# A change to a kernel

A Trainium2 kernel in Tile. Each change is traced through the code before it is run; then its result is given, and at the end why.

## The inputs

From the reference program:

~~~python
D_MODEL = 2048
BATCH = 1
SEQ = 512
DEPTH = 1
ML_HEADS = 8
ML_QK_DIM = D_MODEL // 2 // ML_HEADS
ML_V_DIM = D_MODEL // ML_HEADS
ML_QK_WIDTH = ML_HEADS * ML_QK_DIM
ML_WIDTH = ML_HEADS * ML_V_DIM
GATE_SOFTCAP = 15.0
DN_HEADS = 16
DN_HEAD_DIM = D_MODEL // DN_HEADS
DN_WIDTH = DN_HEADS * DN_HEAD_DIM
CONV_WIDTH = 4
CHUNK = 64
NORM_EPS = 1e-6
IN_SIZES = (ML_QK_WIDTH, ML_QK_WIDTH, ML_WIDTH, ML_WIDTH, ML_WIDTH, ML_HEADS, ML_HEADS,
            3 * DN_WIDTH, DN_WIDTH, DN_HEADS, DN_HEADS,
            D_MODEL, D_MODEL)
IN_DIM = sum(IN_SIZES)
OUT_DIM = ML_WIDTH + DN_WIDTH
kernel_name = "hybrid_mlstm_gdn_gated_merge"
_drawn_inputs = setup_inputs
def setup_inputs(seed: int = 0) -> dict:
    key = jax.random.key(seed)
    ks = jax.random.split(key, 13)
    x = jax.random.normal(ks[0], (BATCH, SEQ, D_MODEL), jnp.float32)
    norm_w = 1.0 + 0.05 * jax.random.normal(ks[1], (DEPTH, D_MODEL), jnp.float32)
    w_in = jax.random.normal(ks[2], (DEPTH, D_MODEL, IN_DIM), jnp.float32) * D_MODEL ** -0.5
    ml_i_bias = 0.1 * jax.random.normal(ks[3], (DEPTH, ML_HEADS), jnp.float32)
    ml_f_bias = 3.0 + 0.5 * jax.random.normal(ks[4], (DEPTH, ML_HEADS), jnp.float32)
    ml_norm_w = 1.0 + 0.05 * jax.random.normal(ks[5], (DEPTH, ML_WIDTH), jnp.float32)
    dn_conv_w = jax.random.normal(ks[6], (DEPTH, CONV_WIDTH, 3 * DN_WIDTH), jnp.float32) * CONV_WIDTH ** -0.5
    dn_a_log = jnp.log(jax.random.uniform(ks[7], (DEPTH, DN_HEADS), jnp.float32, 1.0, 16.0))
    dt = jnp.exp(jax.random.uniform(ks[8], (DEPTH, DN_HEADS), jnp.float32,
                                    math.log(1e-3), math.log(1e-1)))
    dn_dt_bias = dt + jnp.log(-jnp.expm1(-dt))
    dn_norm_w = 1.0 + 0.05 * jax.random.normal(ks[9], (DEPTH, DN_HEAD_DIM), jnp.float32)
    w_out = jax.random.normal(ks[10], (DEPTH, OUT_DIM, D_MODEL), jnp.float32) * OUT_DIM ** -0.5
    final_norm_w = 1.0 + 0.05 * jax.random.normal(ks[11], (D_MODEL,), jnp.float32)
    return {"x": x, "norm_w": norm_w, "w_in": w_in, "ml_i_bias": ml_i_bias,
            "ml_f_bias": ml_f_bias, "ml_norm_w": ml_norm_w, "dn_conv_w": dn_conv_w,
            "dn_a_log": dn_a_log, "dn_dt_bias": dn_dt_bias, "dn_norm_w": dn_norm_w,
            "w_out": w_out, "final_norm_w": final_norm_w}
def setup_inputs(seed=0):
    import zlib
    import numpy as np
    out = dict(_drawn_inputs(seed))
    spreads = {}
    factors = {'ml_i_bias': 64.0, 'ml_norm_w': 8.0, 'dn_norm_w': 4.613}
    for name, (base, spread) in spreads.items():
        noise = np.random.default_rng([zlib.crc32(name.encode()), seed]).standard_normal(out[name].shape)
        drawn = base * np.exp(spread * noise) if base else spread * noise
        out[name] = __import__('jax').numpy.asarray(drawn.astype(out[name].dtype))
    for name, factor in factors.items():
        out[name] = (out[name] * factor).astype(out[name].dtype)
    return out
~~~

## The kernel

This version passes the check below. Parts that the changes do not touch are left out, as marked.

~~~python
from contextlib import ExitStack
import concourse.bass as bass
import concourse.tile as tile
from concourse import mybir
from concourse.masks import make_identity
from concourse._compat import with_exitstack
F32 = mybir.dt.float32
F32R = mybir.dt.float32r
AF = mybir.ActivationFunctionType
ALU = mybir.AluOpType
PSUM = bass.MemoryType.PSUM
DRAM = bass.MemoryType.DRAM
P = 128
S = 512
NC = S // P
D = 2048
KT = D // P
# ... lines 18 to 28 left out
KH = KT // 2
# ... lines 30 to 34 left out
MLH, DNH = 8, 16
ML_Q, ML_K, ML_V, ML_O, ML_Z = 0, 1024, 2048, 4096, 6144
# ... lines 37 to 45 left out
SEVEN = ([("z", ML_Z + c, ML_O + c) for c in range(0, D, NO)]
# ... lines 47 to 67 left out
):
    nc = tc.nc
    ctx.enter_context(tc.manual_schedule(engines={mybir.EngineType.PE}))
    V, A, G, T = nc.vector, nc.scalar, nc.gpsimd, nc.tensor
    cp = ctx.enter_context(tc.tile_pool(name="cp", bufs=1))
    wp = ctx.enter_context(tc.tile_pool(name="wp", bufs=4))
    dr = ctx.enter_context(tc.tile_pool(name="dr", bufs=1, space=DRAM))
    rows_d = dr.tile([49, S], F32, tag="rows", name="rows_d")
    h_d = dr.tile([KT, 16, BS, 4, BS], F32, tag="hd", name="h_d")
    dm_d = dr.tile([DNH + MLH, P, S], F32, tag="dmd", name="dm_d")
# ... lines 78 to 97 left out
    def load_params(tp):
# ... lines 99 to 108 left out
        for ap, n in ((ml_i_bias, MLH), (ml_f_bias, MLH), (dn_a_log, DNH), (dn_dt_bias, DNH)):
            nc.sync.dma_start(bia[:, o:o + n], ap.partition_broadcast(P))
            o += n
        return crs, nr
    def turn_taps(crs, nr, psp, rr):
# ... lines 114 to 119 left out
        nc.sync.dma_start(rows_d[32, :].rearrange("(c t) -> c t", t=P), rr)
        V.tensor_copy(convc, pt[:, 0:192])
        V.tensor_scalar(out=normc[:, 16:32], in0=pt[:, 192:208], scalar1=0.125, scalar2=None, op0=ALU.mult)
        V.tensor_scalar(out=normc[:, 32:33], in0=pt[:, 208:209], scalar1=0.25, scalar2=None, op0=ALU.mult)
# ... lines 124 to 127 left out
        newest["V"] = V.tensor_tensor(out=lo, in0=src, in1=hi.bitcast(F32), op=ALU.subtract).ins
    def behind(eng):
        return tc.issue_after(newest[eng])
# ... lines 131 to 187 left out
    def start(gen, wait=0, by=None):
        active.append([gen, clock["t"] + wait, held["by"] if by is None else by])
# ... lines 190 to 206 left out
    suh, sul = (sap.tile([P, KH, 3, HP], F32R, tag=f"su{n}", name=f"su{n}") for n in "hl")
    pss = ctx.enter_context(ExitStack())
    psj = pss.enter_context(tc.tile_pool(name="psj", bufs=3, space=PSUM))
    psw = pss.enter_context(tc.tile_pool(name="psw", bufs=3, space=PSUM))
    pso = pss.enter_context(tc.tile_pool(name="pso", bufs=2, space=PSUM))
    JB, WB, OB = (psj, "pj"), (psw, "wk"), (pso, "o")
    def proj_cm(col0, before=None, evens=False):
# ... lines 214 to 273 left out
        V.tensor_tensor(out=rs, in0=ss[:, :, 0], in1=ss[:, :, 1], op=ALU.add)
        V.tensor_scalar(out=rs, in0=rs, scalar1=1.0 / D, scalar2=EPS, op0=ALU.mult, op1=ALU.add)
        G.tensor_tensor(out=rs, in0=rs, in1=mhalf, op=ALU.pow)
        V.tensor_scalar(out=rsh, in0=rs, scalar1=0.5, scalar2=None, op0=ALU.mult)
        V.tensor_scalar(out=rsq, in0=rs, scalar1=float(P) ** -0.5, scalar2=None, op0=ALU.mult)
    def make_u(kt):
# ... lines 280 to 283 left out
        done["A"] = A.activation(uh[:, kt, :], pt, AF.Copy, scale=normc[:, kt:kt + 1]).ins
        done["V"] = V.scalar_tensor_tensor(out=ul[:, kt, :], in0=pt, scalar=normc[:, kt:kt + 1],
                                           in1=uh[:, kt, :].bitcast(F32), op0=ALU.mult, op1=ALU.subtract).ins
    UA = 2
    WGAT = (2, 4, 6, 8)
    split_next()
    make_u(0)
    make_u(1)
    pgr = psw.tile([P, S], F32, tag="wk", name="pgr")
    def gate_products(kt):
        T.matmul(pgr[0:112, :], wgp[:, kt, :], uh[:, kt, :], start=(kt == 0), stop=False, skip_group_check=True)
        T.matmul(pgr[0:48, :], wgh[:, kt, :], ul[:, kt, :], start=False, stop=(kt == KT - 1), skip_group_check=True)
    def first_block(kt):
        if kt in WGAT:
            q = slice(4 * WGAT.index(kt), 4 * WGAT.index(kt) + 4)
            rows = slice(q.start * P, q.stop * P)
            for at, col, n in ((0, ML_I, 16), (16, DN_B, 32)):
                with behind("S"):
                    nc.sync.dma_start(wg[:, q, at:at + n], w_in[rows, col:col + n].rearrange("(k p) n -> p k n", p=P))
        if kt == 9:
            with behind("S"):
                taps.extend(load_params(p0))
        if kt == 12:
            with tc.issue_after(done["A"]):
                split_hi(wgh, wg)
            with tc.issue_after(done["V"]):
                split_lo(wgl, wg, wgh)
        if 3 <= kt < 3 + 2 * NC:
            square_x((kt - 3) // 2, (kt - 3) % 2)
        if kt == 3 + 2 * NC:
            token_factors()
        if kt == 14:
            turn_taps(*taps, psw, rr)
        if kt + UA < KT:
            make_u(kt + UA)
        if kt >= GLAG:
            gate_products(kt - GLAG)
    def spill(ps, o, scale, last=False):
        def away(t, to):
            G.tensor_tensor(out=t, in0=t, in1=rsrow["at"], op=ALU.mult)
            G.dma_start(to, t)
            yield 1
        for j in range(2):
            t = wp.tile([P, S], F32, tag="wr" if last else "tg", name="qk0", bufs=NRAW if last else 3)
            with urgent():
                A.mul(t, ps[j], scale)
            start(away(t, qk_d[o + j]), 3 if rsrow else 6)
    rsrow = {}
    ps = proj_cm(ML_Q, before=first_block)
    for kt in range(KT - GLAG, KT):
        gate_products(kt)
    gr0 = wp.tile([112, S], F32, tag="tg", name="gr0", bufs=3)
    A.copy(gr0, pgr[0:112, :])
    spill(ps, 0, float(P) ** -0.5)
    p0s.close()
    sbs = ExitStack()
    sbp = sbs.enter_context(tc.tile_pool(name="sbp", bufs=1))
    s4h, s4l = (sbp.tile([P, KH, HP], F32R, tag=f"s4{n}", name=f"s4{n}") for n in "hl")
    X = sbp.tile([P, 2, 2, NO], F32, tag="X", name="X")
    rsrow["at"] = sbp.tile([P, 2, NO], F32, tag="w2h", name="rsrow", bufs=2)[:, 0, :]
    G.dma_start(rsrow["at"], rows_d[32, :].partition_broadcast(P))
    U1, C22 = ([X[:, q, t, :] for t in range(2)] for q in range(2))
    t2_d = dr.tile([2, KH, P, NO], F32, tag="t2d", name="t2_d")
    us_d = dr.tile([KT, 2, P, S], F32, tag="usd", name="us_d")
    def u_sums():
        uf, sf = X[:, 0, :, :], X[:, 1, :, :].rearrange("p a (b n) -> p (a b) n", n=HP)
        a11, a21, a12, a22 = uf[:, 0, 0:HP], uf[:, 0, HP:S], uf[:, 1, 0:HP], uf[:, 1, HP:S]
        for i in range(KH):
            with behind("V"):
                V.tensor_tensor(out=uf, in0=uh[:, 2 * i:2 * i + 2, :].bitcast(F32),
                                in1=ul[:, 2 * i:2 * i + 2, :].bitcast(F32), op=ALU.add)
                V.tensor_tensor(out=sf[:, 0], in0=a21, in1=a22, op=ALU.add)
                V.tensor_tensor(out=sf[:, 1], in0=sf[:, 0], in1=a11, op=ALU.subtract)
                V.tensor_tensor(out=sf[:, 2], in0=a11, in1=a21, op=ALU.subtract)
                V.tensor_tensor(out=sf[:, 3], in0=a12, in1=sf[:, 1], op=ALU.subtract)
            yield 3
            for hi, lo, src in ((suh[:, i], sul[:, i], sf[:, 0:3]), (s4h[:, i], s4l[:, i], sf[:, 3])):
                with behind("A"):
                    A.copy(hi, src)
                with behind("V"):
                    V.tensor_tensor(out=lo, in0=src, in1=hi.bitcast(F32), op=ALU.subtract)
            yield 2
    acol = cp.tile([P, NC, MLH], F32, tag="acol", name="acol")
    emcol = cp.tile([P, NC, MLH], F32, tag="emcol", name="emcol")
# ... lines 368 to 373 stand in the diff
            return rows[i // 3][0:n, i % 3, :]
        pgt = psw.tile([P, NC, 112], F32, tag="wk", name="pgt")
        for c in range(NC):
            T.transpose(pgt[:, c, :], gr0[:, c * P:(c + 1) * P], ident[0:112, 0:112])
        sml = sbp.tile([P, 2, NO], F32, tag="t13", name="sml").rearrange("p a n -> p (a n)")[:, 0:240 * NC]
        sml = sml.rearrange("p (i c n) -> p i c n", c=NC, n=24)
        gt = row(P, 8)[:, 0:48 * NC].rearrange("p (c n) -> p c n", n=48)
        V.tensor_copy(gt, pgt[:, :, 0:48])
        V.tensor_tensor(out=gt, in0=gt, in1=pgt[:, :, 64:112], op=ALU.add)
        V.tensor_tensor(out=gt, in0=gt, in1=rs.unsqueeze(2).to_broadcast([P, NC, 48]), op=ALU.mult)
        tb = sml[:, 0, :, 0:16]
        A.activation(tb, gt[:, :, 16:32], AF.Tanh, scale=0.5)
        V.tensor_scalar(out=beta, in0=tb, scalar1=0.5, scalar2=0.5, op0=ALU.mult, op1=ALU.add)
        cf = sml[:, 1, :, 0:16]
        V.tensor_tensor(out=cf, in0=gt[:, :, 0:16], in1=bia[:, 0:16].unsqueeze(1).to_broadcast([P, NC, 16]), op=ALU.add)
        A.activation(cf, cf, AF.Tanh, scale=1.0 / CAP)
        y, e, z, z2, sr, sp = (sml[:, i] for i in range(2, 8))
        V.tensor_scalar(out=y[:, :, 0:8], in0=cf[:, :, 8:16], scalar1=-CAP, scalar2=None, op0=ALU.mult)
        V.tensor_tensor(out=y[:, :, 8:24], in0=gt[:, :, 32:48], in1=bia[:, 32:48].unsqueeze(1).to_broadcast([P, NC, 16]), op=ALU.add)
        V.tensor_scalar(out=cf[:, :, 0:8], in0=cf[:, :, 0:8], scalar1=CAP, scalar2=None, op0=ALU.mult)
        V.scalar_tensor_tensor(out=e, in0=y, scalar=-1.0, in1=y, op0=ALU.mult, op1=ALU.max)
        A.activation(e, e, AF.Exp, scale=-1.0)
        V.tensor_scalar(out=z, in0=e, scalar1=2.0, scalar2=None, op0=ALU.add)
        V.reciprocal(z, z)
        V.tensor_tensor(out=z, in0=z, in1=e, op=ALU.mult)
        V.tensor_tensor(out=z2, in0=z, in1=z, op=ALU.mult)
        V.tensor_scalar(out=sr, in0=z2, scalar1=2.0 / 17.0, scalar2=2.0 / 15.0, op0=ALU.mult, op1=ALU.add)
        for n in (13, 11, 9, 7, 5, 3, 1):
            V.tensor_tensor(out=sr, in0=sr, in1=z2, op=ALU.mult)
            V.tensor_scalar(out=sr, in0=sr, scalar1=2.0 / n, scalar2=None, op0=ALU.add)
        V.tensor_tensor(out=sr, in0=sr, in1=z, op=ALU.mult)
        V.scalar_tensor_tensor(out=sp, in0=y, scalar=0.0, in1=sr, op0=ALU.max, op1=ALU.add)
        V.tensor_scalar(out=sp[:, :, 0:8], in0=sp[:, :, 0:8], scalar1=-1.0, scalar2=None, op0=ALU.mult)
        ea = sml[:, 8, 0, 0:16]
        A.activation(ea, bia[:, 16:32], AF.Exp)
        V.scalar_tensor_tensor(out=sp[:, :, 8:24], in0=sp[:, :, 8:24], scalar=-1.0,
                               in1=ea.unsqueeze(1).to_broadcast([P, NC, 16]), op0=ALU.mult, op1=ALU.mult)
        yield 23
        pri = psw.tile([P, S], F32, tag="wk", name="pri")
        prf = psw.tile([P, S], F32, tag="wk", name="prf")
        prg = pso.tile([P, S], F32, tag="o", name="prg")
        for c in range(NC):
            tsl = slice(c * P, (c + 1) * P)
            T.transpose(pri[0:MLH, tsl], cf[:, c, 0:8], ident)
            T.transpose(prf[0:MLH, tsl], sp[:, c, 0:8], ident)
            T.transpose(prg[0:DNH, tsl], sp[:, c, 8:24], ident)
        ir, fr, gr, msk = row(MLH, 0), row(MLH, 1), row(DNH, 2), row(DNH, 3)
        A.copy(ir, pri[0:MLH, :])
        V.tensor_copy(fr, prf[0:MLH, :])
        V.tensor_copy(gr, prg[0:DNH, :])
        G.memset(msk, 1.0)
        G.memset(msk.rearrange("p (c t) -> p c t", t=P)[:, :, 0:1], 0.0)
        br, mr, gam = row(MLH, 4), row(MLH, 5), row(DNH, 6)
        V.tensor_tensor_scan(out=gam, data0=msk, data1=gr, initial=0.0, op0=ALU.mult, op1=ALU.add)
        nc.scalar.dma_start(rows_d[16:32, :], gam)
        A.activation(gr, gam, AF.Exp)
        nc.scalar.dma_start(rows_d[33:49, :], gr)
        V.tensor_tensor_scan(out=br, data0=msk[0:MLH, :], data1=fr, initial=0.0, op0=ALU.mult, op1=ALU.add)
        V.tensor_tensor_scan(out=mr, data0=fr, data1=ir, initial=0.0, op0=ALU.add, op1=ALU.max)
        iw, ar, nr, er = row(MLH, 7), ir, br, mr
        V.tensor_tensor(out=ar, in0=ir, in1=br, op=ALU.subtract)
        V.tensor_tensor(out=nr, in0=br, in1=mr, op=ALU.subtract)
        A.activation(iw[:, 0:P], nr[:, 0:P], AF.Exp)
        for c in range(1, NC):
            A.activation(iw[:, c * P:(c + 1) * P], nr[:, c * P:(c + 1) * P], AF.Exp, bias=mr[:, c * P - 1:c * P])
        A.activation(er, mr, AF.Exp, scale=-1.0)
        nc.scalar.dma_start(rows_d[0:8, :], nr)
        nc.scalar.dma_start(rows_d[8:16, :], iw)
        yield 12
        pc = psw.tile([P, NC, 32], F32, tag="wk", name="pc")
        for c in range(NC):
            tsl = slice(c * P, (c + 1) * P)
            T.transpose(pc[:, c, 16:32], gam[:, tsl], ident[0:DNH, 0:DNH])
# ... lines 447 to 452 stand in the diff
        V.tensor_copy(emcol, pc[:, :, 8:16])
    def seven_stage(sbp, su, s4, X, t2_d, w_, k0, blocks, sinks, hook, queue, beside=()):
        suh, sul = su
        s4h, s4l = s4
        U1, C22 = ([X[:, q, t, :] for t in range(2)] for q in range(2))
        quads = [(kind, c1, c2, b, g, i) for b, (kind, c1, c2) in enumerate(blocks)
                 for g in "AB" for i in range(KH)]
        rawq, partq, sums = [], {}, {}
        def quad_parts():
            _, c1, c2, b, g, i = quads[len(rawq)]
            r = sbp.tile([P, 3, NO], F32, tag="wr3", name="wr3", bufs=3)
            k1, k2 = (slice((k0 + 2 * i + n) * P, (k0 + 2 * i + n + 1) * P) for n in range(2))
            if g == "A":
                src = (w_[k1, c1:c1 + NO], w_[k1, c2:c2 + NO], w_[k2, c2:c2 + NO])
            else:
                src = (w_[k2, c1:c1 + NO], w_[k2, c2:c2 + NO], t2_d[b % 2, i])
            rawq.append(r)
            return [(r[:, n, :], src[n]) for n in range(3)]
        def load_quad():
            if len(rawq) == len(quads):
                return
            with tc.high_priority(offset=2 * PRIO):
                for to, src in quad_parts():
                    newest["S"] = nc.sync.dma_start(to, src).ins
        def split(src, wide):
            if wide:
                hi, lo = (sbp.tile([P, 2, NO], F32R, tag=f"w2{n}", name=f"w{n}", bufs=2) for n in "hl")
            else:
                hi, lo = (wp.tile([P, 1, NO], F32R, tag=f"w{n}", name=f"w{n}", bufs=NSPL) for n in "hl")
            split_hi(hi, src)
            split_lo(lo, src, hi)
            return [(hi[:, n, :], lo[:, n, :]) for n in range(2 if wide else 1)]
        def first_sums(r):
            ts = wp.tile([P, 1, NO], F32, tag="tg", name="ts", bufs=3)
            t13 = sbp.tile([P, 2, NO], F32, tag="t13", name="t13")
            V.tensor_tensor(out=t13, in0=r[:, 1:3, :], in1=r[:, 0:2, :], op=ALU.subtract)
            V.tensor_tensor(out=ts[:, 0, :], in0=r[:, 2, :], in1=t13[:, 0, :], op=ALU.subtract)
            return ts, t13
        def prep_sums(q):
            if q >= len(quads) or q in partq:
                return
            _, c1, c2, b, g, i = quads[q]
            r = rawq[q]
            with tc.high_priority(offset=2 * PRIO):
                if g == "A":
                    ts, t13 = sums.pop(q) if q in sums else first_sums(r)
                    p_ = split(ts, False)
                    queue.dma_start(t2_d[b % 2, i], ts[:, 0, :])
                    partq[q] = (p_ + split(r[:, 0:1, :], False), t13)
                else:
                    ts = wp.tile([P, 1, NO], F32, tag="tg", name="ts", bufs=3)
                    with behind("V"):
                        V.tensor_tensor(out=ts[:, 0, :], in0=r[:, 0, :], in1=r[:, 2, :], op=ALU.subtract)
                    partq[q] = (split(ts, False), r[:, 0:2, :])
        def prep_pair(q):
            if q < len(quads):
                p_, pair = partq[q]
                with tc.high_priority(offset=2 * PRIO):
                    w2 = split(pair, True)
                partq[q] = p_ + w2 if quads[q][4] == "A" else w2 + p_
        JW, OO = ((psj, "pj"), (psw, "wk")), ((pso, "o"),) * 2
        def half2(t):
            return slice(HP + t.start, HP + t.stop)
        LHS = {"A": (lambda i, t: (suh[:, i, 1, t], sul[:, i, 1, t]),
                     lambda i, t: (uh[:, 2 * i, t], ul[:, 2 * i, t]),
                     lambda i, t: (suh[:, i, 0, t], sul[:, i, 0, t]),
                     lambda i, t: (suh[:, i, 2, t], sul[:, i, 2, t])),
               "B": (lambda i, t: (uh[:, 2 * i + 1, t], ul[:, 2 * i + 1, t]),
                     lambda i, t: (s4h[:, i, t], s4l[:, i, t]),
                     lambda i, t: (uh[:, 2 * i + 1, half2(t)], ul[:, 2 * i + 1, half2(t)]))}
        def copy1(t, p1):
            with urgent(3):
                A.copy(U1[t], p1)
        def seven(n0, kind, c1, c2):
            m6, m1, m5, m7 = ([pool.tile([P, NO], F32, tag=t, name="ps") for pool, t in banks_] for banks_ in (OO, JW, JW, JW))
            ends = {"A": (lambda t: copy1(t, m6[t]), lambda t: add(U1[t], U1[t], m1[t]),
                          lambda t: add(C22[t], U1[t], m5[t]), lambda t: add(C22[t], C22[t], m7[t])),
                    "B": sinks[kind](c1, c2, m1, m5, m7, n0 + 2 * KH >= len(quads))}
            def product(n, m):
                g, i = "AB"[n // KH], n % KH
                ps = ((m6, m1, m5, m7) if g == "A" else (m1, m5, m7))[m]
                hi, lo = partq[n0 + n][m]
                for t in range(2):
                    ah, al = LHS[g][m](i, slice(t * P, (t + 1) * P))
                    T.matmul(ps[t], ah, hi, start=(g == "A" and i == 0), stop=False, skip_group_check=True)
                    T.matmul(ps[t], ah, lo, start=False, stop=False, skip_group_check=True)
                    T.matmul(ps[t], al, hi, start=False, stop=(i == KH - 1), skip_group_check=True)
                    if i == KH - 1:
                        ends[g][m](t)
                tick()
# ... lines 543 to 549 stand in the diff
                load_quad()
                for m in range(4 if n < KH else 3):
                    if n == N - 3 and m == 2:
                        prep_sums(n0 + N - 1)
                        prep_pair(n0 + N - 1)
                    product(n, m)
            load_quad()
            last = n0 + N == len(quads)
            for n, m in ((N - 2, 0), (N - 2, 1), (N - 1, 0), (N - 1, 1), (N - 2, 2), (N - 1, 2)):
                if (n, m) == (N - 2, 1):
                    prep_sums(n0 + N)
                if (n, m) == (N - 1, 0):
                    prep_pair(n0 + N)
                    load_quad()
                if last and (n, m) == (N - 1, 1):
                    hook()
                product(n, m)
        def lead(apart=False):
            for _ in range(3):
                if apart:
                    for to, src in quad_parts():
                        with behind("S"):
                            nc.sync.dma_start(to, src)
                        yield 2
                else:
                    load_quad()
                    yield 2
            if apart:
                with behind("V"):
                    sums[0] = first_sums(rawq[0])
                yield 4
            prep_sums(0)
            if apart:
                yield 1
            prep_pair(0)
            yield 1
        return lead, seven
    def add(x, a, b):
        with urgent(3):
            V.tensor_tensor(out=x, in0=a, in1=b, op=ALU.add)
    def spare(last):
        return wp.tile([P, NO], F32, tag="tg" if last else "wr", name="to", bufs=3 if last else NRAW)
    def sink_flat(dst, func, scale):
        def sink(c1, c2, m1, m5, m7, last):
            def out_(ps, c, col):
                o = spare(last)
                with urgent(3):
                    A.activation(o, ps, func, scale=scale[:, c:c + 1])
                nc.scalar.dma_start(dst(c, col), o)
            def late(x_, c, col):
                with behind("A"):
                    A.activation(x_, x_, func, scale=scale[:, c:c + 1])
                    nc.scalar.dma_start(dst(c, col), x_)
                yield 1
            def end5(t):
                add(m5[t], U1[t], m5[t])
                out_(m5[t], t, c2)
                start(late(C22[t], 2 + t, c2), 1)
            def end7(t):
                add(U1[t], U1[t], m7[t])
                start(late(U1[t], 2 + t, c1), 2)
            return (lambda t: out_(m1[t], t, c1)), end5, end7
        return sink
    def sink_z(c1, c2, m1, m5, m7, last):
        col = c1 - ML_Z
        zs, os_ = {}, {}
        def end1(t):
            zs[t] = spare(False)
            with urgent(3):
                A.mul(zs[t], m1[t], rs[:, t:t + 1])
        def end5(t):
            add(m5[t], U1[t], m5[t])
            os_[t] = spare(False)
            with urgent(3):
                A.activation(os_[t], m5[t], AF.Tanh, scale=rsh[:, t:t + 1])
            start(late(zs[t], os_[t], t), 5 + 5 * t)
        def late(z, o, c):
            th = spare(True)
            with behind("A"):
                if c > 1:
                    A.mul(z, z, rs[:, c:c + 1])
                    A.activation(o, o, AF.Tanh, scale=rsh[:, c:c + 1])
                A.activation(th, z, AF.Tanh, scale=0.5)
# ... lines 633 to 644 left out
    def sink_s(c1, c2, m1, m5, m7, last):
        def late(z, c, col):
            th = spare(True)
            with behind("A"):
                if c > 1:
                    A.mul(z, z, rs[:, c:c + 1])
                A.activation(th, z, AF.Tanh, scale=0.5)
# ... lines 652 to 656 left out
        def out_(ps, t, col, wait):
            z = spare(False)
            with urgent(3):
                A.mul(z, ps, rs[:, t:t + 1])
            start(late(z, t, col), wait + 4 * t)
        def end5(t):
            add(m5[t], U1[t], m5[t])
            out_(m5[t], t, c2, 5)
        def end7(t):
            add(U1[t], U1[t], m7[t])
            start(late(U1[t], 2 + t, c1), 12 + 4 * t)
            start(late(C22[t], 2 + t, c2), 14 + 4 * t)
        return (lambda t: out_(m1[t], t, c1, 4)), end5, end7
    def sink_q(c1, c2, m1, m5, m7, last):
        def place(o, c, a):
            to = qt_d[a * 4:(a + 1) * 4].rearrange("h (j r) (n a c) -> r (h j) n a c", r=BS, n=NC, c=BS)
            ov = o.rearrange("p (m c) -> p m c", c=BS)
            for b in range(4):
                G.dma_start(to[:, :, c, b, :], ov[b * BS:(b + 1) * BS])
                if b % 2:
                    yield 1
        def turned(x_, c, a, scale):
            if scale is not None:
                with behind("A"):
                    A.mul(x_, x_, scale[:, c:c + 1])
            if a:
                with behind("A"):
                    nc.scalar.dma_start(k_d[c], x_)
            o = spare(False)
            with behind("V"):
                V.transpose(o, x_)
            yield 1
            yield from place(o, c, a)
        def end1(t):
            o = spare(False)
            with urgent(3):
                A.mul(m1[t], m1[t], rs[:, t:t + 1])
                V.transpose(o, m1[t])
            start(place(o, t, 0), 2 + 3 * t)
        def end5(t):
            add(m5[t], U1[t], m5[t])
            z = spare(False)
            with urgent(3):
                A.mul(z, m5[t], rsq[:, t:t + 1])
            start(turned(z, t, 1, None), 10 + 4 * t)
        def end7(t):
            add(U1[t], U1[t], m7[t])
            start(turned(U1[t], 2 + t, 0, rs), 16 + 3 * t)
            start(turned(C22[t], 2 + t, 1, rsq), 22 + 4 * t)
        return end1, end5, end7
    SINK = {"q": sink_q, "g": sink_flat(lambda c, col: tg_d[c, :, col - GATE:col - GATE + NO], AF.Tanh, rsh),
            "v": sink_flat(lambda c, col: v_d[c, :, col - ML_V:col - ML_V + NO], AF.Copy, rs),
            "z": sink_z, "s": sink_s}
    def scaled_u(k0):
        rr = wp.tile([P, S], F32, tag="wr", name="rr0", bufs=NRAW)
        with behind("S"):
            nc.sync.dma_start(rr, rows_d[32, :].partition_broadcast(P))
        yield 4
        for k in range(k0, k0 + 2):
            lo = wp.tile([P, S], F32R, tag="wr", name="ulo", bufs=NRAW)
            hi = wp.tile([P, S], F32R, tag="wr", name="uhi", bufs=NRAW)
            t = lo.bitcast(F32)
            with behind("V"):
                V.tensor_tensor(out=t, in0=uh[:, k, :].bitcast(F32), in1=ul[:, k, :].bitcast(F32), op=ALU.add)
            yield 1
            with behind("V"):
                V.tensor_tensor(out=t, in0=t, in1=rr, op=ALU.mult)
            with behind("A"):
                A.copy(hi, t)
            yield 1
            with behind("V"):
                V.tensor_tensor(out=lo, in0=t, in1=hi.bitcast(F32), op=ALU.subtract)
            with behind("A"):
                nc.scalar.dma_start(us_d[k, 0], hi.bitcast(F32))
            yield 2
            with behind("A"):
                nc.scalar.dma_start(us_d[k, 1], lo.bitcast(F32))
            yield 1
    def decay(n):
        mirror = n < DNH and n % 2
# ... lines 737 to 767 stand in the diff
                nc.sync.dma_start(to[:, k, :].bitcast(F32), us_d[k, n])
    def scaled_back():
        t = 0
        for at, k in sorted([(4 * i + 5, 2 * i) for i in range(KH)] + [(4 * KH + 3 * i + 5, 2 * i + 1) for i in range(KH - 2)]
                            + [(7 * KH + 2 + i, KT - 3 + 2 * i) for i in range(2)]):
            if at > t:
                yield at - t
                t = at
            put_u(k)
    ahead[-1] = scaled_back()
    def begin_mixers():
        limit[0] = nlast
        prepare(nfront - 1)
    lead, seven = seven_stage(sbp, (suh, sul), (s4h, s4l), X, t2_d, w_in, 0, SEVEN, SINK, begin_mixers, G, ahead)
    start(gates())
    start(u_sums(), 4)
    start(lead(), 36)
    for a, b in QK[1:]:
        spill(proj_cm((ML_Q, ML_K)[a] + b * NB), 2 * QKFIRST * a + 2 * b, 1.0 if a else float(P) ** -0.5, (a, b) == QK[-1])
    for b, blk in enumerate(SEVEN):
        seven(2 * KH * b, *blk)
    while active:
        tick()
    sbs.close()
    sas.close()
    wks, wkbs = ExitStack(), ctx.enter_context(ExitStack())
    wk = wks.enter_context(tc.tile_pool(name="wkp", bufs=2))
    wkb = wkbs.enter_context(tc.tile_pool(name="wkb", bufs=2, side="right"))
    NYP = 2
    yps = []
    for i in range(NYP):
        t = wkb.tile([P, S + 3], F32, tag=f"yp{i}", name=f"yp{i}", bufs=1)
        G.memset(t[:, 0:3], 0.0)
        yps.append(t)
    tb = wk.tile([P, 2 * NC, P], F32, tag="tb", name="tb", bufs=1)
    G.memset(tb, 0.0)
    ta = wk.tile([64, 2 * NC, 64], F32, tag="ta", name="ta", bufs=1)
    G.memset(ta, 0.0)
    cnt = {"yp": 0}
    def row_bcast(r, name):
        t = wk.tile([P, NC, P], F32, tag="rb", name=name, bufs=3)
        G.dma_start(t.rearrange("p c t -> p (c t)"), rows_d[r, :].partition_broadcast(P))
        return t
    def load_decay(t, n):
        with behind("S"):
            nc.sync.dma_start(t.rearrange("p c t -> p (c t)"), dm_d[n])
    def bc(col, n):
        return col.unsqueeze(2).to_broadcast([P, NC, n])
    def conv_in(ps, level=1):
        yp = yps[cnt["yp"] % NYP]
        cnt["yp"] += 1
        with urgent(level):
            A.copy(yp[:, 3:S + 3], ps)
        return yp
    def conv_silu(ps, ct, dst, level=1, yp=None):
        if yp is None:
            yp = conv_in(ps, level)
        with urgent(level):
            A.mul(dst, yp[:, 3:S + 3], convc[:, 144 + ct:145 + ct])
        for j in (2, 1, 0):
            V.scalar_tensor_tensor(out=dst, in0=yp[:, j:j + S], scalar=convc[:, 48 * j + ct:48 * j + ct + 1], in1=dst,
                                   op0=ALU.mult, op1=ALU.add)
    def silu_end(dst, then=None):
        with behind("A"):
            A.activation(dst, dst, AF.Silu)
        if then is not None:
            turn(*then)
        yield 1
    def token_norms(pk, dst):
        jk = wk.tile([P, P], F32, tag="jk", name="njk", bufs=1)
        for c in range(NC):
            with urgent():
                A.activation(jk, pk[:, c, :], AF.Square, accum_out=dst[:, c:c + 1])
    def turn(src, dst, out=None, lag=5):
        o = dst if dst is not src and len(dst.shape) == 3 else wk.tile([P, NC, P], F32, tag="to", name="to", bufs=2)
        V.transpose(o if len(src.shape) == 3 else o.rearrange("p n c -> p (n c)"), src)
        start(travel(o, dst, out, lag > 3), lag if out else 2)
    def travel(o, dst, out, apart):
        d = dst if len(dst.shape) == 4 else dr.tile([16, BS, 4, BS], F32, tag="td", name="td", bufs=8)
        ov = o.rearrange("p n (j c) -> p (n j) c", c=BS)
# ... lines 848 to 888 left out
        V.tensor_scalar(out=nk, in0=nk, scalar1=EPS, scalar2=None, op0=ALU.add)
# ... lines 890 to 912 left out
        G.tensor_tensor(out=nk, in0=nk, in1=half, op=ALU.pow)
# ... lines 914 to 963 left out
        V.tensor_scalar(out=qe, in0=qe, scalar1=EPS, scalar2=EPS * P, op0=ALU.add, op1=ALU.mult)
# ... lines 965 to 1076 left out
        G.tensor_tensor(out=rsd, in0=ssq, in1=mhalf, op=ALU.pow)
        G.tensor_tensor(out=g, in0=g, in1=bc(rsd, P), op=ALU.mult)
# ... lines 1079 to 1114 left out
    def ml_head(h):
# ... lines 1116 to 1129 left out
        G.dma_start(iwb.rearrange("p c t -> p (c t)"), rows_d[8 + h, :].partition_broadcast(P))
        yield 4
        w = wkb.tile([P, NC, P], F32, tag="mw", name="wm", bufs=1)
        load_decay(w, DNH + h)
# ... lines 1134 to 1146 left out
        G.tensor_tensor(out=qi, in0=qi, in1=iwb, op=ALU.mult)
# ... lines 1148 to 1186 left out
        V.scalar_tensor_tensor(out=sm, in0=v1[:, :, NB], scalar=-1.0, in1=v1[:, :, NB], op0=ALU.mult, op1=ALU.max)
        V.tensor_tensor(out=sm, in0=sm, in1=emcol[:, :, h], op=ALU.max)
        V.scalar_tensor_tensor(out=sm, in0=sm, scalar=EPS, in1=sm, op0=ALU.mult, op1=ALU.mult)
        V.scalar_tensor_tensor(out=sm, in0=sq, scalar=1.0 / NB, in1=sm, op0=ALU.mult, op1=ALU.add)
        G.tensor_tensor(out=sm, in0=sm, in1=mhalf, op=ALU.pow)
# ... lines 1192 to 1208 left out
    def split_scaled(hi, lo, src, w):
        A.activation(hi, src, AF.Copy, scale=w)
        V.scalar_tensor_tensor(out=lo, in0=src, scalar=w, in1=hi.bitcast(F32), op0=ALU.mult, op1=ALU.subtract)
    def load_h():
        raws_ = []
        def load():
            if len(raws_) < KH:
# ... lines 1216 to 1232 left out
        for i in range(KH):
# ... lines 1234 to 1240 left out
    for h in range(MLH):
# ... lines 1242 to 1247 left out
    he_d = dr.tile([KH, P, S], F32, tag="hed", name="he_d")
    def h_raw(i):
        if i == KH - 1:
# ... lines 1251 to 1259 left out
    def h_pair(i, raw):
        su = late["sa"].tile([P, 2, 3, HP], F32R, tag=f"su{i}", name="tu", bufs=1) if i < KH - 1 else late["su7"]
# ... lines 1262 to 1275 left out
    def h_sums():
# ... lines 1277 to 1280 left out
        for i in range(KH - 1):
            yield from h_pair(i, raws_[i])
            if i + 2 < KH - 1:
                raws_.append(h_raw(i + 2))
            yield 3
    def h_last():
        raw = h_raw(KH - 1)
        yield 5
        yield from h_pair(KH - 1, raw)
    def load_h2():
# ... lines 1291 to 1305 left out
        for n, k in enumerate(order):
# ... lines 1307 to 1334 left out
    def wide_block(nb, pools, place, then=(), behind_=0, ending=range(NC)):
        sl = slice(nb * NO, (nb + 1) * NO)
        ps = [pool.tile([P, NO], F32, tag=t, name="py") for pool, t in pools]
# ... lines 1338 to 1360 left out
        for n, (kt, c0) in enumerate(order):
# ... lines 1362 to 1386 left out
    t2o_d = dr.tile([2, KH, P, NO], F32, tag="t2o", name="t2o_d")
# ... lines 1388 to 1401 left out
    def sink_y(c1, c2, m1, m5, m7, last):
# ... lines 1403 to 1428 left out
        start(half_b(), 4 * KH + 2)
# ... lines 1430 to 1447 left out
    def load_hm():
# ... lines 1449 to 1459 left out
        for n, k in enumerate(LAST):
# ... lines 1461 to 1467 left out
    def sink_last(c1, c2, m1, m5, m7):
        ty = {}
        def half_b():
# ... lines 1471 to 1502 left out
            with behind("S"):
                nc.sync.dma_start(fin["fw"], final_norm_w.partition_broadcast(P))
# ... lines 1505 to 1517 left out
        start(half_b(), 4 * KH)
# ... lines 1519 to 1532 left out
    def last_block():
        hf, fw, sb = fin["hf"], fin["fw"], late["sb"]
        ps = [pool.tile([P, NO], F32, tag=t, name="py") for pool, t in ((pso, "o"), (pso, "o"), (psj, "pj"), (psw, "wk"))]
# ... lines 1536 to 1539 left out
        def load_tail():
            for n in range(0, KLAST, 3):
                r = sb.tile([P, 3, NO], F32, tag="wr3", name="wrt", bufs=3)
                for i, k in enumerate(tail[n:n + 3]):
# ... lines 1544 to 1548 left out
        def split_tail():
            for n, k in enumerate(tail):
# ... lines 1551 to 1561 left out
        def beside():
            yield 10
            for c in range(NC):
                with behind("S"):
                    nc.sync.dma_start(tgs[c], tg_d[c, :, nsl])
                for n, a in enumerate(range(0, HD, NO)):
# ... lines 1568 to 1577 left out
        def done_c(c):
            o, r = hf[:, c, nsl], rf[:, c:c + 1]
            with urgent(3 + c):
                V.scalar_tensor_tensor(out=tgs[c], in0=tgs[c], scalar=1.0, in1=ps[c], op0=ALU.add, op1=ALU.mult)
                joined[c] = V.tensor_tensor(out=o, in0=tgs[c], in1=o, op=ALU.add).ins
                A.activation(fin["jk"], o, AF.Square, scale=float(D) ** -0.5, accum_out=ssf[:, c, 3:4])
# ... lines 1584 to 1595 left out
        start(beside(), 3)
# ... lines 1597 to 1604 left out
        for c in range(NC):
            for n, kt in enumerate(tail):
# ... lines 1607 to 1618 left out
    for b, blk in enumerate(OUTS):
        seven(2 * KH * b, *blk)
# ... lines 1621 to 1629 left out
def kernel(**inputs):
    import numpy as _np
    import concourse.bacc as _bacc
    from concourse.bass_utils import run_bass_kernel_spmd as _run
# ... lines 1634 to 1646 left out
~~~

## The check

Each version is built for the chip and then run in the instruction-level simulator with its race detector on. The run must end, and the outputs must be finite and agree with the reference within bounds. A version can fail by a data race, a semaphore race, a deadlock, NaN or inf, wrong values, a read of memory that it has not written, or a refusal by the build. The simulator fills memory that was never written with NaN and refuses most reads of bytes that still belong to an earlier tile. Tile gives a tile its slot at its first write; tiles of one tag take their slots in the order in which the code first writes them, while other ready work may be reordered; a deadlock over slots is found when the kernel is built. The race detector takes semaphore waits and drains, with what follows from them, as order. Queue order serves between TensorE's matmuls and transposes, except in the row-tile case below; on another engine it does not order a compute instruction's write after an earlier compute instruction's read, whatever the distance. It also counts as data races, when nothing orders them, two engines on one PSUM bank and 32-partition quadrant, reads included; two matmuls from different row tiles of one tiling mode into one bank and quadrant; and two Pool instructions in which different Q7 cores both read or both write the same 16 partitions, the cores being counted from each operand's start partition. A wait on an engine's compute instruction covers its earlier compute instructions. Most reads of SBUF or PSUM bytes last written under another tensor's name are refused, padding included.

## Change 1, to the kernel above

~~~diff
--- before.py
+++ after.py
@@ -368,6 +368,7 @@
     ngam = cp.tile([P, NC, DNH], F32, tag="ngam", name="ngam")
     negeg = cp.tile([P, NC, DNH], F32, tag="negeg", name="negeg")
     beta = cp.tile([P, NC, DNH], F32, tag="beta", name="beta")
+    pgam = sbp.tile([P, NC, DNH], F32, tag="pgam", name="pgam")
     def gates():
         rows = [sbp.tile([P, 3, S], F32, tag="wr3", name="grow", bufs=3) for _ in range(3)]
         def row(n, i):
@@ -447,6 +448,7 @@
             T.transpose(pc[:, c, 0:8], ar[:, tsl], ident[0:MLH, 0:MLH])
             T.transpose(pc[:, c, 8:16], er[:, tsl], ident[0:MLH, 0:MLH])
         A.activation(negeg, pc[:, :, 16:32], AF.Exp)
+        V.tensor_copy(pgam, pc[:, :, 16:32])
         V.tensor_scalar(out=ngam, in0=pc[:, :, 16:32], scalar1=-1.0, scalar2=None, op0=ALU.mult)
         V.tensor_scalar(out=negeg, in0=negeg, scalar1=-1.0, scalar2=None, op0=ALU.mult)
         V.tensor_copy(acol, pc[:, :, 0:8])
@@ -543,7 +545,7 @@
             N = 2 * KH
             for n in range(N - 2):
                 b = n0 // N
-                if b < len(beside) and beside[b] and n == (KH - 1 if b + 1 < len(beside) else 0):
+                if b < len(beside) and beside[b] and n == (0 if b + 1 == len(beside) else KH - 1 if 0 < b <= KH else KH - 3):
                     start(beside[b])
                 prep_sums(n0 + n + 1)
                 prep_pair(n0 + n + 1)
@@ -737,31 +739,35 @@
         bias, row = (ngam[:, :, n], 16 + n) if n < DNH else (acol[:, :, n - DNH], n - DNH)
         flat = spare(False)
         t = flat.rearrange("p (c t) -> p c t", t=P)
-        G.dma_start(flat, rows_d[row, :].partition_broadcast(P))
-        if mirror:
-            pgam = sbp.tile([P, NC], F32, tag="pgam", name="pgam", bufs=1)
-            G.tensor_scalar(out=pgam, in0=bias, scalar1=-1.0, scalar2=None, op0=ALU.mult)
-        yield 3
+        with behind("S"):
+            nc.sync.dma_start(flat, rows_d[row, :].partition_broadcast(P))
+        yield 5
         for a, b in (((0, 0), (64, 64)) if mirror else ((0, 0),)):
             v = t[a:(a + 64 if mirror else P), :, b:P]
             G.affine_select(out=v, in_=v, pattern=[[0, NC], [1, P - b]], channel_multiplier=-1, base=0,
                             compare_op=ALU.is_ge, fill=-1e30)
         yield 2
-        with behind("A"):
-            for c in range(NC):
+        for c in range(NC):
+            with behind("A"):
                 if mirror:
                     A.activation(t[0:64, c, :], t[0:64, c, :], AF.Exp, bias=bias[0:64, c:c + 1])
                     A.activation(t[64:P, c, 64:P], t[64:P, c, 64:P], AF.Exp, bias=bias[64:P, c:c + 1])
-                    A.activation(t[64:P, c, 0:64], t[64:P, c, 0:64], AF.Exp, scale=-1.0, bias=pgam[64:P, c:c + 1])
+                    A.activation(t[64:P, c, 0:64], t[64:P, c, 0:64], AF.Exp, scale=-1.0, bias=pgam[64:P, c, n:n + 1])
                 else:
                     A.activation(t[:, c, :], t[:, c, :], AF.Exp, bias=bias[:, c:c + 1])
+            if c < NC - 1:
+                yield 1
+        with behind("A"):
             nc.scalar.dma_start(dm_d[n], flat)
         yield 1
+    def decays(b):
+        for n in range(ND * b, min(ND * b + ND, DNH + MLH)):
+            start(decay(n))
+            yield 6
+    ND = 5
     ahead = [None] + [scaled_u(k) for k in range(0, KT, 2)] + [None] * (len(SEVEN) - KH - 1)
-    def decays():
-        for n in range(DNH + MLH):
-            yield from decay(n)
-    ahead[KH + 1] = decays()
+    for b in range(ND):
+        ahead[b and KH + b] = decays(b)
     def put_u(k):
         for n, to in enumerate((uh, ul)):
             with behind("S"):
~~~

### Trace

1. The hunks in order.
 - Hunk 1 adds `pgam`, an F32 tile [P, NC, DNH] in `sbp`, under its own tag.
 - Hunk 2 adds a VectorE copy `pc[:, :, 16:32]` -> `pgam` in `gates()`, between the Exp into `negeg` and the `ngam` write. It touches the `wk` bank that holds `pc`.
 - Hunk 3 alters the start index n of `beside[b]` inside `seven`.
 - Hunk 4 moves the row load from GpSimd to Sync, drops the per-decay `pgam` tile and its GpSimd write, and spreads the activations over ticks. It also replaces the single `decays()` at `ahead[KH + 1]` by `decays(b)` for b in 0..4. It touches `wr` slots, `rows_d`, `dm_d` and the list `ahead`.

2. Sizes. `S = 512`, `P = 128`, so NC = 4. `D = 2048`, so KT = 16 and KH = 8. `X` is [P, 2, 2, NO] and `sf` is cut into four pieces of HP. `uf` takes two rows of `uh`, each S wide, so NO = 512 and HP = 256. The new `pgam` holds 4 * 16 * 4 = 256 bytes per partition where the old one held 16. The growth is 240 bytes before padding, which is small.

3. Is `pgam` right and written before it is read? Columns 16:32 of `pc` are `T.transpose(pc[:, c, 16:32], gam[:, tsl], ...)`, so `pgam[:, c, n]` is gamma. The old value was `bias * -1.0` with bias = -gamma, which is the same number. The operand `pgam[64:P, c, n:n + 1]` is [64, 1] and starts at partition 64, the same start as its input. The shape is that of a per-partition bias, which ScalarE accepts as a pointer operand. The VectorE copy reads F32 PSUM and writes SBUF, which is legal. It shares the bank with the ScalarE Exp. The pair is read against read, which the Trainium skill's PSUM page counts as a collision when simultaneous. `V.tensor_scalar(out=ngam, in0=pc...)` stood in the same relation, and Tile's bank-level dependency tracking puts a wait between the two engines. This closes.

4. Do the decays in block 0 come after the gates in the code? `start(gates())` precedes the `QK[1:]` projections, with yields of 23 and 12, 35 ticks in all. `start(lead(), 36)` comes later still, and its quads must exist before `seven(0, ...)` reads `partq[0]`. `ahead[0]` starts at n = 5, after 5 * 4 = 20 products of block 0, each with a `tick()`. So the gates writes to `ngam`, `acol`, `pgam` and `rows_d` are traced first, and Tile orders each read after them. This closes.

5. The start index. For b = 0 and b = 9, 10, 11 it is KH - 3 = 5. For b = 1..8 it is 7, as before. For the last b it is 0, as before. Each value lies in `range(N - 2)` = 0..13, so each entry starts once. This closes.

6. The row load on Sync. `nc.sync.dma_start(flat, rows_d[row, :].partition_broadcast(P))` has no cast, so HWDGE may carry it. `scaled_u` uses the same form with `rows_d[32, :]`. The GpSimd `affine_select` follows after `yield 5`, and Tile gives it the wait on the DMA.

7. Tile life of `flat`. One decay runs 5 + 2 + 3 = 10 ticks up to its store, and a new one starts every 6 ticks, so about two are live where one was before. In block 0, decays start at ticks near 20, 26, 32, 38 and 44. The z sink takes `zs` for two t at product (B, 0) and `os_` for two t at (B, 1). Whether 4 + 2 live `wr` tiles fit depends on NRAW, whose line is left out. No finding can be drawn here.

8. The activations. For mirror heads, rows 0:64, rows 64:128 right and rows 64:128 left are each covered for each c. The three yields fall between c = 0..3. The store follows all four. The values match the old code.

9. Which decays are scheduled? `range(ND * b, min(ND * b + ND, DNH + MLH))` with ND = 5 gives:
 - b = 0: n = 0..4
 - b = 1: 5..9
 - b = 2: 10..14
 - b = 3: 15..19
 - b = 4: 20..23
All 24 are named. The index `b and KH + b` gives 0, 9, 10, 11, 12.

10. Is index 12 free? The list has 1 + 8 + (len(SEVEN) - 9) = len(SEVEN) entries, and `ahead[-1] = scaled_back()` is executed after the loop. The full text of `SEVEN` is left out, so its length is counted from its sinks. Each block does two column groups of 512.
 - "z": `range(0, D, NO)` gives 4 blocks, z paired with o.
 - "v": `v_d[c, :, col - ML_V ...]`, width 2048, 2 blocks.
 - "s": the silu of the DN gate, width 2048, 2 blocks.
 - "g": two gates of D_MODEL, 4096 columns, 4 blocks.
 - "q": `place` writes `qt_d[a * 4:(a + 1) * 4]` regardless of column, so there is one block, 512 columns of q and 512 of k.
The sum is 4 + 2 + 2 + 4 + 1 = 13. `SINK` has no other kind, and the DN q, k and v pass through the channel-major convolution instead.

11. With 13 entries the last index is 12, the very slot given to `decays(4)`. Could the generator survive elsewhere? `beside[b]` is read only at `start(beside[b])`, and `decays(4)` has not been started when the entry is replaced. An unstarted generator runs nothing, so n = 20..23 are never computed. The old single entry stood at 9, clear of the last one. If `SEVEN` were shorter than 13, `ahead[12]` would raise an index error; only 14 or more would save it, and the sinks leave no columns for that.

12. What reads the missing tiles? `load_decay(w, DNH + h)` in `ml_head(h)` reads `dm_d[16 + h]`. For h = 0..3 that is 16..19, written in block 11. For h = 4 it is `dm_d[20]`, and h = 5, 6, 7 read 21..23. `nc.scalar.dma_start(dm_d[n], flat)` in `decay` is the only printed store to `dm_d`. So the read at head 4 takes DRAM bytes that were never written. The weights `w` would otherwise multiply the scores of four mLSTM heads, so the bytes are really used.

13. Other places. `scaled_back` still starts at n = 0 of block 12, and the `us_d` rows are written in blocks 1..8. `pgam` is last read by n = 15 in block 11, before `sbs.close()`. Nothing fails there.

14. Weighing. The overwritten entry is certain on any schedule once `SEVEN` has 13 blocks, a count that rests on the sinks rather than on the left-out list. The `wr` slot pressure of step 7 is only possible, though as a build deadlock it would be met earlier. The forecast is a read of never-written `dm_d[20]` at the fifth mLSTM head.

Verdict before the run: it reads memory that it has not written, or goes out of bounds (chance of passing: 14 in 100).

### Result

The version produced NaN or inf.

~~~text
NonfiniteError: dm_d_68 has 65536 nan elements, 100%
~~~

## Trying a fix

Steps 10 to 12 found it: `dm_d_68` is `dm_d`, and 65536 = 128 * 512 is one whole `dm_d[n]` slab, likely `dm_d[20]`. This repair starts `decays(4)` and keeps `scaled_back()`; the last block can run both, leaving earlier blocks unchanged.

~~~diff
--- before.py
+++ after.py
@@ -767,5 +767,5 @@
     ND = 5
     ahead = [None] + [scaled_u(k) for k in range(0, KT, 2)] + [None] * (len(SEVEN) - KH - 1)
-    for b in range(ND):
+    for b in range(ND - 1):
         ahead[b and KH + b] = decays(b)
     def put_u(k):
@@ -774,4 +774,5 @@
                 nc.sync.dma_start(to[:, k, :].bitcast(F32), us_d[k, n])
     def scaled_back():
+        start(decays(ND - 1), 4 * (KH - 3))
         t = 0
         for at, k in sorted([(4 * i + 5, 2 * i) for i in range(KH)] + [(4 * KH + 3 * i + 5, 2 * i + 1) for i in range(KH - 2)]
~~~

`scaled_back` now starts `decays(4)` with a wait of 20 ticks, so decays 20 to 23 begin near ticks 20, 26, 32 and 38 of the last block, and the last stores near 48. All 24 slabs are then stored before the mixers load them. At most two more `wr` tiles are live, as in blocks 9 to 11. The left-out `NRAW` and last block leave some risk of a slot deadlock, but blocks with the same load built. Chance of passing: 82 in 100.

The patched version passed the check.

The run confirms that starting `decays(4)` inside `scaled_back` stores the missing slabs; the patched version was not run on a chip. It cures the fault, as both generators now run. No part of the change and no overlap is given up: the four decays run beside `scaled_back` in the last block. The value of `NRAW` stands in a left-out line, and the pass shows only that the slots sufficed. Sharing all 24 decays among entries 0, 9, 10 and 11 would be another place to mend.

## Why change 1 failed

The deciding rule comes from the code: a list entry assigned twice keeps only the second generator, and a generator that was never started runs none of its body. The check's NaN fill makes the lost stores visible. Before the change, one generator at `ahead[KH + 1]` yielded all the decays, and the later `ahead[-1]` assignment did not reach it. By the code a chip would also be harmed (not run): four mLSTM heads would load stale HBM bytes as decay weights.

The trace in hindsight. The cause was reached: the trace foresaw a read of a never-written slab, which the simulator met as NaN fill. Steps 9 to 12 decided it, with step 11 fixing the overwrite.

Step 10's count of 13 rested on the sinks, because most of `SEVEN` is left out. The result supports it: fewer blocks would raise an index error, and more would leave `decays(4)` in place. Step 12's use of `w` in the scores rested on left-out lines.

The doubt in step 7 about `wr` slots is settled as far as the build: the failing version was built and run, so no slot deadlock was found. The patched version has none either, though it adds four decays to the last block.

To carry over. When one scheduled generator is split over several entries of a list, write out every index and compare it with later assignments to the same list, negative indices included. Then check that each produced tile still has a started producer.
